# A change to a kernel

A Trainium2 kernel in raw Bass. Each change is traced through the code before it is run; then its result is given, and at the end why.

## The inputs

From the reference program:

~~~python
D_MODEL = 2048
BATCH = 1
SEQ = 256
DEPTH = 2
CHUNK = 64
N_META = 16
ROPE_THETA = 500000.0
NORM_EPS = 1e-5
N_A_LAYERS = DEPTH // 2
N_B_LAYERS = DEPTH - N_A_LAYERS
A_HEADS = 8
A_HEAD_DIM = D_MODEL // (2 * A_HEADS)
A_ROT = A_HEAD_DIM // 4
A_QBLOCK = 128
B_HEAD_DIM = 64
B_Q_HEADS = D_MODEL // B_HEAD_DIM
B_KV_HEADS = 4
B_GROUP = B_Q_HEADS // B_KV_HEADS
B_ROT = B_HEAD_DIM // 4
WINDOW = 128
WINDOW_CHUNKS = WINDOW // CHUNK
DEPTH_2 = 1
Q_BLOCK = 128
SB_HEAD_DIM = 128
SB_WIDTH = D_MODEL // 4
SB_HEADS = SB_WIDTH // SB_HEAD_DIM
FOX_HEAD_DIM = 128
FOX_WIDTH = D_MODEL // 4
FOX_HEADS = FOX_WIDTH // FOX_HEAD_DIM
RWKV_HEAD_DIM = 64
RWKV_WIDTH = D_MODEL // 2
RWKV_HEADS = RWKV_WIDTH // RWKV_HEAD_DIM
DECAY_LORA = 64
AAA_LORA = 64
GATE_LORA = 160
RWKV_IN = 3 * RWKV_WIDTH + DECAY_LORA + AAA_LORA + GATE_LORA
N_BRANCHES = 3
N_IN = 3 * SB_WIDTH + 3 * FOX_WIDTH + FOX_HEADS + RWKV_IN + N_BRANCHES * D_MODEL
D_FF = 4 * D_MODEL
RMS_EPS = 1e-6
def setup_inputs(seed=0):
    out = dict(first_inputs(seed))
    for name, value in second_inputs(seed + 1).items():
        if name != "x":
            out[name + "_2"] = value
    return out
def setup_inputs(seed=0):
    import zlib
    import numpy as np
    out = dict(_drawn_inputs(seed))
    spreads = {}
    factors = {'a_lambda_k2': 3.162,
     'a_subln': 4.431,
     'kv_norm': 8.0,
     'b_norm': 8.0,
     'b_sinks': 8.0,
     'rwkv_k_k_2': 51.884,
     'rwkv_ln_w_2': 2.737,
     'rwkv_ln_b_2': 25.241}
    for name, (base, spread) in spreads.items():
        noise = np.random.default_rng([zlib.crc32(name.encode()), seed]).standard_normal(out[name].shape)
        drawn = base * np.exp(spread * noise) if base else spread * noise
        out[name] = jnp.asarray(drawn.astype(out[name].dtype))
    for name, factor in factors.items():
        out[name] = (out[name] * factor).astype(out[name].dtype)
    return out
~~~

## The kernel

This version passes the check below. Parts that the changes do not touch are left out, as marked.

~~~python
from contextlib import ExitStack
import concourse.bass as bass
import numpy as np
from concourse import mybir
ALU = mybir.AluOpType
ACT = mybir.ActivationFunctionType
F32 = mybir.dt.float32
F32R = mybir.dt.float32r
AX = mybir.AxisListType
D = 2048
SEQ = 256
META = 16
NT = SEQ + META
KT = D // 128
# ... lines 15 to 18 left out
GROUPS_B = 4
SB_HEADS = 4
RW_TILES = 8
# ... lines 22 to 29 left out
TILES = [("a", 8 * HEADS_A), ("a_out", 16), ("kv", 4), ("b", 8 * GROUPS_B), ("b_out", 16), ("rw", 3),
         ("small", 4), ("fill", 8 * RW_TILES - 3), ("mix", 48), ("mix_out", 16), ("mlp", 2 * FF_TILES)]
# ... lines 32 to 36 left out
    at, n = {}, 0
    for name, size in sizes:
        at[name] = (n, n + size)
        n += size
    return at, n
P_AT, P_N = columns([(g, KT) for g in ("a", "kv", "b", "fin", "mix_pre", "mix_post", "mlp_pre", "mlp_post")]
                    + [("lam", 4), ("subln", 2), ("sinks", 32), ("mu_wa", 1), ("mu_g", 2), ("bf", 1),
                       ("rw", 10 * RW_TILES)])
# ... lines 45 to 51 left out
class Steps:
    def __init__(self, sem, names):
        self.sem, self.per = sem, len(names)
        self.at_ = {n: k + 1 for k, n in enumerate(names)}
        assert len(self.at_) == self.per
        self.now = 0
    def step(self, name):
        self.now += 1
        if self.at_[name] != self.now:
            raise ValueError(f"step {name} out of order, at {self.now}")
        self.now %= self.per
        return 1
    def at(self, name, i=0):
        return self.at_[name] + self.per * i
def ran(i):
    return not isinstance(i, int) or i >= 0
def repeat(eng, n, body):
    body(0)
# ... lines 70 to 75 stand in the diff
            return ctx.enter_context(nc.sbuf_tensor(name, shape, dtype))
        def sem(name):
# ... lines 78 to 88 left out
        with nc.sbuf_tensor("arena", [128, ARENA], F32) as arena:
            pass
        gh, gl = sb("gh", [128, KT, SEQ], F32R), sb("gl", [128, KT, SEQ], F32R)
        PAIR = 2 * KT * SEQ
        ps = ctx.enter_context(nc.psum_tensor("ps", [128, 8, 512], F32))
# ... lines 94 to 111 left out
        hi_done, lo_done, tile_done = sem("hi_done"), sem("lo_done"), sem("tile_done")
# ... lines 113 to 115 left out
        def phase(name, **steps):
            return {e: Steps(sem(f"{name}_{e}"), s.split()) for e, s in steps.items()}
        def done(phase_name, t, i=0, per=0):
            return FIRST[phase_name] + t + 1 + per * i
        def round_weights(act, phase_name, t, i=0, per=0):
            m = FIRST[phase_name] + t
            if m >= N_TILES:
                return
            act.wait_ge(raw_in[m % 2], 32 * (m // 2 + 1) + 16 * per * i)
            if m >= 2:
                act.wait_ge(tile_done, m - 1 + per * i)
            nc.scalar.activation(wh[:, m % 2, :, :].rearrange("p a b -> p (a b)"),
# ... lines 128 to 134 stand in the diff
            for acc, rh, rl, kts in parts:
# ... lines 136 to 141 stand in the diff
                                     start=False, stop=False)
            for acc, rh, rl, kts in parts:
                for kt in kts:
                    if kt % 8 == 0:
                        pe.wait_ge(lo_done, 2 * q + kt // 8 + 1 + 2 * per * i)
                    ins = nc.tensor.matmul(acc[0:m, 0:n], wl[:, slot, kt, 0:m], rh[:, kt, 0:n],
                                           start=False, stop=(kt == kts[-1]))
            return ins
        ALL = range(KT)
        def first(i, t, split):
            return split if isinstance(i, int) and i == 0 and t == 0 else None
        def mm(o, lhsT, rhs, start=True, stop=True):
            return nc.tensor.matmul(o, lhsT, rhs, start=start, stop=stop)
        class Split:
            def __init__(self, name, src, pair, n):
                self.src, self.pair, self.n = src, pair, n
                s = phase(name, a="h0 h1 h2 h3", v="l0 l1 l2 l3")
                self.A, self.V = s["a"], s["v"]
            def act(self, eng, V, written):
                for k in range(4):
                    f = slice(4 * k, 4 * k + 4)
                    eng.wait_ge(V.sem, V.at(written[k]) if isinstance(written[k], str) else written[k])
                    nc.scalar.activation(self.pair[0][:, f, 0:self.n], self.src[:, f, 0:self.n], ACT.Copy)\
                        .then_inc(self.A.sem, self.A.step(f"h{k}"))
            def dve(self, eng, quarters=range(4)):
                for k in quarters:
                    f = slice(4 * k, 4 * k + 4)
                    eng.wait_ge(self.A.sem, self.A.at(f"h{k}"))
# ... lines 170 to 172 left out
        class Norm:
            def __init__(self, name, src, n, eps_col, outs, residual=None, written=None, after=None):
                self.written, self.after = written, after
                self.src, self.n, self.eps_col, self.outs, self.residual = src, n, eps_col, outs, residual
                s = phase(name, a="sq0 sq1 sq2 sq3 root", t="s0 s1 s2 s3",
                          v="var rstd " + " ".join(
                              f"o{k}_{kt}" + (f" r{kt - 4}" if residual is not None and kt >= 4 else "")
# ... lines 180 to 186 left out
            def act(self, eng):
                for k in range(4):
                    if self.after is not None and k >= 2:
                        round_weights(eng, self.after, k - 2)
                    if self.written is not None:
                        eng.wait_ge(self.written[0].sem, self.written[1][k])
                    if k >= 2:
                        eng.wait_ge(self.T.sem, self.T.at(f"s{k - 2}"))
# ... lines 195 to 197 left out
                eng.wait_ge(self.V.sem, self.V.at("var"))
# ... lines 199 to 203 left out
            def pe(self, eng):
                for k in range(4):
                    eng.wait_ge(self.A.sem, self.A.at(f"sq{k}"))
# ... lines 207 to 211 left out
            def dve(self, eng):
                n, V = self.n, self.V
                eng.wait_ge(self.T.sem, self.T.at("s3"))
# ... lines 215 to 217 left out
                eng.wait_ge(self.A.sem, self.A.at("root"))
                nc.vector.reciprocal(self.rstd, self.rstd)\
                    .then_inc(V.sem, V.step("rstd"))
                eng.wait_ge(V.sem, V.at("rstd"))
                def residual(kt):
                    eng.wait_ge(V.sem, V.at(f"o0_{kt}"))
                    x = self.residual[:, kt, 0:n]
                    nc.vector.tensor_tensor(x, x, self.outs[0][1][:, kt, 0:n], ALU.add)\
                        .then_inc(V.sem, V.step(f"r{kt}"))
                for k, (gain, dst, split) in enumerate(self.outs):
                    if k:
                        eng.wait_ge(self.outs[k - 1][2].V.sem, self.outs[k - 1][2].V.at("l3"))
                    for kt in range(KT):
                        nc.vector.scalar_tensor_tensor(
                            out=dst[:, kt, 0:n], in0=self.src[:, kt, 0:n], scalar=p(gain, kt), in1=self.rstd,
                            op0=ALU.mult, op1=ALU.mult)\
                            .then_inc(V.sem, V.step(f"o{k}_{kt}"))
                        if self.residual is not None and kt >= 4:
                            residual(kt - 4)
                        if split is not None and kt % 4 == 3 and kt > 3:
                            eng.wait_ge(V.sem, V.at(f"o{k}_{kt - 4}"))
                            split.dve(eng, range(kt // 4 - 1, kt // 4))
                    if split is not None:
                        eng.wait_ge(V.sem, V.at(f"o{k}_{KT - 1}"))
# ... lines 242 to 245 left out
        class Product:
# ... lines 247 to 250 left out
            def pe(self, eng):
                def body(i):
                    for t in range(8):
                        if ran(i if t >= 4 else i - 1):
                            eng.wait_ge(self.V.sem, self.V.at(f"t{(t - 4) % 8}", i if t >= 4 else i - 1))
                        tile(eng, self.units, t, i, 8, [(ps[:, t % 4, :], *self.rhs, ALL)], self.n,
                             ready=first(i, t, self.split))\
                            .then_inc(tile_done, 1)
# ... lines 259 to 264 left out
            def dve(self, eng):
                def body(i):
                    for t in range(8):
                        eng.wait_ge(tile_done, done(self.units, t, i, 8))
                        o = self.dst[:, bass.ds(8 * i + t, 1), 0:self.n]
                        acc = ps[:, t % 4:t % 4 + 1, 0:self.n]
                        if self.add:
                            nc.vector.tensor_tensor(o, acc, o, ALU.add)\
                                .then_inc(self.V.sem, self.V.step(f"t{t}"))
                        else:
                            nc.vector.tensor_copy(o, acc)\
                                .then_inc(self.V.sem, self.V.step(f"t{t}"))
# ... lines 277 to 310 left out
        def attn_a_pe(pe):
            A, T, V = SA["a"], SA["t"], SA["v"]
            qk, v, p0, p1, pm = fa["qk"], fa["v"], fa["p0"], fa["p1"], fa["pm"]
            def body(i):
                for t in range(6):
                    if t == 0:
                        if ran(i - 1):
                            pe.wait_ge(V.sem, V.at("vm", i - 1))
# ... lines 319 to 326 left out
                    tile(pe, "a", t, i, 8, [(ps[:, t % 4, :], hh, hl, ALL)], NT,
                         ready=first(i, t, split_a)).then_inc(tile_done, 1)
# ... lines 329 to 359 left out
                for t in (6, 7):
                    pe.wait_ge(A.sem, A.at(f"qk{t - 4}", i))
                    tile(pe, "a", t, i, 8, [(ps[:, t % 4, :], hh, hl, ALL)], NT).then_inc(tile_done, 1)
# ... lines 363 to 387 left out
        def attn_a_act(act):
            A, T, V = SA["a"], SA["t"], SA["v"]
            def body(i):
                for t in range(4):
                    act.wait_ge(tile_done, done("a", t, i, 8))
                    if ran(i - 1):
                        act.wait_ge(T.sem, T.at("scores", i - 1))
                    nc.scalar.activation(fa["qk"][:, t, :], ps[:, t, 0:NT], ACT.Copy)\
                        .then_inc(A.sem, A.step(f"qk{t}"))
                    round_weights(act, "a", t + 2, i, 8)
                for d in range(2):
                    act.wait_ge(tile_done, done("a", 4 + d, i, 8))
                    if ran(i - 1):
                        act.wait_ge(T.sem, T.at("vt", i - 1))
                    nc.scalar.activation(fa["vT"][:, d, :], ps[:, d, 0:NT], ACT.Copy)\
                        .then_inc(A.sem, A.step(f"v{d}"))
                    round_weights(act, "a", d + 6, i, 8)
                act.wait_ge(V.sem, V.at("nb", i))
                if ran(i - 1):
                    act.wait_ge(T.sem, T.at("wt", i - 1))
                def e(k, rows, o, s):
                    nc.scalar.activation(o, s, ACT.Exp, bias=st[0:rows, A_NB + k:A_NB + k + 1], scale=SCALE_A,
                                                accum_out=st[0:rows, A_RS + k:A_RS + k + 1])\
                        .then_inc(A.sem, A.step(f"e{k}"))
                for a in range(2):
                    e(a, 128, fa["p0"][:, a, :], ps[:, 4, 144 * a:144 * a + 144])
                for a in range(2):
                    e(2 + a, 128, fa["p1"][:, a, :], ps[:, 5 + a, 0:NT])
                for a in range(2):
                    e(4 + a, META, fa["pm"][0:META, a, :], ps[0:META, 4, 288 + META * a:288 + META * (a + 1)])
                for d in range(2):
                    act.wait_ge(tile_done, done("a", 6 + d, i, 8))
                    if ran(i - 1):
                        act.wait_ge(V.sem, V.at("og1", i - 1))
                    nc.scalar.activation(fa["ga"][:, d, :], ps[:, 2 + d, 0:NT], ACT.Silu)\
                        .then_inc(A.sem, A.step(f"g{d}"))
                    round_weights(act, "a", d + 8, i, 8)
                act.wait_ge(T.sem, T.at("wt", i))
                nc.scalar.activation(fa["wT"], ps[:, 4, 0:384], ACT.Copy)\
                    .then_inc(A.sem, A.step("wT"))
                act.wait_ge(T.sem, T.at("pv", i))
                nc.scalar.activation(fa["sqo"], ps[:, 6:8, 0:NT], ACT.Square)\
                    .then_inc(A.sem, A.step("sqo"))
                act.wait_ge(V.sem, V.at("var", i))
                nc.scalar.activation(fa["rstd"], fa["rstd"], ACT.Sqrt)\
                    .then_inc(A.sem, A.step("root"))
            repeat(act, HEADS_A, body)
        def attn_a_dve(dve):
# ... lines 436 to 441 left out
            def body(i):
# ... lines 443 to 471 left out
                nc.vector.tensor_copy(fa["v"][0:META, 2, :], ps[0:META, 0, 0:256])\
                    .then_inc(V.sem, V.step("vm"))
# ... lines 474 to 521 left out
        SK = phase("kv", a="c0 c1 c2 c3", t="vt",
                   v="shuf rsin rcos radd zero " + " ".join(f"k{g}_{h}" for g in range(4) for h in range(2)) + " v vm")
        fb = carve([("pair", PAIR), ("kd", 4, 2 * NT), ("vB", 3, 256), ("kv", 4, NT), ("sh", 2, NT)])
        def kv_pe(pe):
            for t in range(4):
                tile(pe, "kv", t, 0, 0, [(ps[:, t, :], hh, hl, ALL)], NT,
                     ready=first(0, t, split_kv)).then_inc(tile_done, 1)
            pe.wait_ge(SK["a"].sem, SK["a"].at("c3"))
# ... lines 530 to 535 left out
            ins\
                .then_inc(SK["t"].sem, SK["t"].step("vt"))
        def kv_act(act):
            for t in range(4):
                act.wait_ge(tile_done, done("kv", t))
                nc.scalar.activation(fb["kv"][:, t, :], ps[:, t, 0:NT], ACT.Copy)\
                    .then_inc(SK["a"].sem, SK["a"].step(f"c{t}"))
                round_weights(act, "kv", t + 2)
        def kv_dve(dve):
            V = SK["v"]
            swap = [r ^ 8 if r < 16 else r for r in range(32)]
            x, sh = fb["kv"][:, 0:2, :], fb["sh"]
            dve.wait_ge(SK["a"].sem, SK["a"].at("c1"))
# ... lines 549 to 566 left out
            dve.wait_ge(SK["t"].sem, SK["t"].at("vt"))
            nc.vector.tensor_copy(fb["vB"][:, 0:2, :], ps[:, 4, :].rearrange("p (a b) -> p a b", a=2))\
                .then_inc(V.sem, V.step("v"))
# ... lines 570 to 577 stand in the diff
                       for j in range(4)))
        f2 = carve([("pair", PAIR), ("kd", 4, 2 * NT), ("vB", 3, 256), ("q", 4, 256), ("sh", 4, 256), ("xc", 4, 256), ("kg", 2 * NT), ("vg", 3, 64),
                    ("sk", 8), ("p0", 2, 144), ("p1", 2, NT), ("wk0", 512), ("wk1", 256), ("wkm", 512),
                    ("gb", 4, 256), ("stb", 32)])
        B_MX, B_SM, B_NB, B_SN, B_RS, B_RR = 0, 4, 8, 12, 16, 20
        def attn_b_pe(pe):
# ... lines 584 to 595 stand in the diff
                        pe.wait_ge(V.sem, V.at(f"o{j - 1}", i))
                    else:
                        if ran(i - 1):
                            pe.wait_ge(V.sem, V.at("o3", i - 1))
                    for a in range(2):
# ... lines 601 to 606 left out
                        mm(o[:, 0:NT], q[:, j, 128:256], ka, stop=False)
                        mm(o[:, 192:256], c("low", 1), c("neg", 1), start=False, stop=False)
# ... lines 609 to 616 stand in the diff
                    for a in range(2):
                        nc.tensor.transpose(ps[:, 7, 256 * a:256 * a + 128], p0[:, a, 0:128], c("ident"))
                        nc.tensor.transpose(ps[:, 7, 256 * a + 128:256 * a + 256], p1[:, a, 0:128], c("ident"))
                        nc.tensor.transpose(ps[:, 4, 128 * a:128 * a + 128], p1[:, a, 128:256], c("ident"))
                        nc.tensor.transpose(ps[0:META, 5, 256 * a:256 * a + 128], p0[:, a, 128:144], c("ident"))
                        ins = nc.tensor.transpose(ps[0:META, 5, 256 * a + 128:256 * a + 256], p1[:, a, 256:NT],
# ... lines 623 to 628 stand in the diff
                        o = ps[64 * a:64 * a + 64, 6, :]
                        mm(o[:, 0:256], vg[0:META, 2, :], f2["wkm"][0:META, 256 * a:256 * a + 256], stop=False)
                        mm(o[:, 0:256], vg[:, 0, :], f2["wk0"][:, 256 * a:256 * a + 256], start=False, stop=False)
# ... lines 632 to 649 stand in the diff
                        act.wait_ge(T.sem, T.at(f"wt{j - 1}" if j else "wt3", i if j else i - 1))
                    for k in range(4):
                        o, s = ((f2["p0"][:, k, :], ps[:, 4, 144 * k:144 * k + 144]) if k < 2 else
                                (f2["p1"][:, k - 2, :], ps[:, 3 + k, 0:NT]))
                        nc.scalar.activation(o, s, ACT.Exp, bias=stb[:, B_NB + k:B_NB + k + 1], scale=SCALE_B,
                                                    accum_out=stb[:, B_RS + k:B_RS + k + 1])\
# ... lines 656 to 671 stand in the diff
            swap = [r ^ 8 if r < 16 else r for r in range(32)]
            cos = c("cos_b")[:, 0:256].unsqueeze(1).to_broadcast([128, 4, 256])
            sin = c("sin_b")[:, 0:256].unsqueeze(1).to_broadcast([128, 4, 256])
            dve.wait_ge(SK["v"].sem, SK["v"].at("vm"))
            def body(i):
                if ran(i - 1):
                    dve.wait_ge(T.sem, T.at("pv3", i - 1))
                nc.vector.tensor_copy(f2["kg"].unsqueeze(1), f2["kd"][:, bass.ds(i, 1), :])\
                    .then_inc(V.sem, V.step("kg"))
                nc.vector.tensor_copy(f2["vg"][:, 0:2, :], f2["vB"][:, 0:2, bass.ds(64 * i, 64)])\
                    .then_inc(V.sem, V.step("vg"))
                nc.vector.tensor_copy(f2["vg"][0:META, 2:3, :], f2["vB"][0:META, 2:3, bass.ds(64 * i, 64)])\
# ... lines 684 to 690 stand in the diff
                    .then_inc(V.sem, V.step("shuf"))
                dve.wait_ge(V.sem, V.at("shuf", i))
                nc.vector.tensor_tensor(f2["sh"], f2["sh"], sin, ALU.mult)\
                    .then_inc(V.sem, V.step("rsin"))
                dve.wait_ge(V.sem, V.at("rsin", i))
                nc.vector.tensor_tensor(f2["q"], f2["xc"], f2["sh"], ALU.add)\
                    .then_inc(V.sem, V.step("radd"))
                for j in range(4):
                    sink = f2["sk"][:, 2 * j:2 * j + 2].unsqueeze(1).to_broadcast([128, 2, 2])
# ... lines 700 to 717 left out
                    dve.wait_ge(A.sem, A.at(f"es{j}", i))
# ... lines 719 to 730 left out
                    nc.vector.tensor_copy(f2["wk1"], ps[:, 4, 0:256])\
                        .then_inc(V.sem, V.step(f"w1{j}"))
                    nc.vector.tensor_copy(f2["wkm"][0:META, :], ps[0:META, 5, :])\
                        .then_inc(V.sem, V.step(f"wm{j}"))
                    dve.wait_ge(T.sem, T.at(f"pv{j}", i))
                    dve.wait_ge(A.sem, A.at(f"g{j}", i))
# ... lines 737 to 743 stand in the diff
        split_mix = Split("split_mix", og, (hh, hl), SEQ)
        norm_mix = Norm("norm_mix", xT, SEQ, 1, [("mix_pre", og, split_mix)],
                        written=(norm_fin.V, [norm_fin.V.at(f"o0_{4 * k + 3}") for k in range(4)]))
        SR = phase("rw_in", a="r k v")
        SS = phase("rw_small", a="wa g0 g1 tanh sig0 sig1 f", v=" ".join(
# ... lines 749 to 755 left out
        ga = arena[:, ARENA - KT * SEQ:ARENA].rearrange("p (a b) -> p a b", a=KT)
        if 24 * 256 + 1024 + 12 * 512 + 384 + 10 + 896 > ARENA - KT * SEQ:
# ... lines 758 to 762 left out
        def rw_in_pe(pe):
            for t in range(3):
                tile(pe, "rw", t, 0, 0, [(ps[:, t, :], hh, hl, ALL)], SEQ,
                     ready=first(0, t, split_mix)).then_inc(tile_done, 1)
            for t, m in enumerate((128, SB_HEADS, 128, 32)):
                tile(pe, "small", t, 0, 0, [(ps[:, 3 + t, :], hh, hl, ALL)], SEQ, m=m).then_inc(tile_done, 1)
        def rw_in_act(act):
# ... lines 770 to 772 left out
            for t, n in enumerate("rkv"):
                act.wait_ge(tile_done, done("rw", t))
                nc.scalar.activation(raw_rkv[n], ps[:, t, 0:256], ACT.Copy)\
                    .then_inc(SR["a"].sem, SR["a"].step(n))
                round_weights(act, "rw", t + 2)
            act.wait_ge(tile_done, done("small", 0))
            nc.scalar.activation(zs[:, 0, :], ps[:, 3, 0:256], ACT.Copy)\
                .then_inc(A.sem, A.step("wa"))
            round_weights(act, "small", 2)
            round_weights(act, "small", 3)
            act.wait_ge(tile_done, done("small", 3))
# ... lines 784 to 799 left out
        def rw_in_dve(dve):
# ... lines 801 to 803 left out
            for k, (name, j, rows, ready) in enumerate((("mu_wa", 0, 128, "wa"), ("mu_g", 0, 128, "g0"),
                                                        ("mu_g", 1, 32, "g1"))):
                z = zs[0:rows, k, :]
                dve.wait_ge(SS["a"].sem, SS["a"].at(ready))
# ... lines 808 to 840 left out
        def fills(i):
            return 5 if isinstance(i, int) and i == RW_TILES - 1 else 8
        def fill(pe, i, parts):
            for part in parts:
                t, k = part // 6, part % 6
# ... lines 846 to 848 left out
                acc = ps[:, 6 + t % 2, 0:SEQ]
                if k == 0:
                    pe.wait_ge(hi_done, q + 1 + 8 * i)
                    if ran(i if t >= 2 else i - 1):
                        pe.wait_ge(SF["a"].sem, SF["a"].at(f"f{(t - 2) % 8}", i if t >= 2 else i - 1))
                if k < 4:
                    for kt in range(4 * k, 4 * k + 4):
                        mm(acc, wh[:, q % 2, kt, :], hh[:, kt, 0:SEQ], start=(kt == 0), stop=False)
                        mm(acc, wh[:, q % 2, kt, :], hl[:, kt, 0:SEQ], start=False, stop=False)
                else:
                    pe.wait_ge(lo_done, 2 * q + k - 3 + 16 * i)
                    for kt in range(8 * (k - 4), 8 * (k - 4) + 8):
                        ins = mm(acc, wl[:, q % 2, kt, :], hh[:, kt, 0:SEQ], start=False, stop=(kt == 15))
                    if k == 5:
                        ins.then_inc(tile_done, 1)
        def take(act, i, t):
            if t >= fills(i):
                return
            acc = ps[:, 6 + t % 2, 0:SEQ]
            if t < 5:
                round_weights(act, "fill", t + 2, i, 8)
                dst = fr["z"][:, bass.ds(i + 8 * t, 1), :] if t < 3 else ga[:, bass.ds(2 * i + t - 3, 1), :]
                nc.scalar.activation(dst, acc.unsqueeze(1), ACT.Copy)\
                    .then_inc(SF["a"].sem, SF["a"].step(f"f{t}"))
            else:
                act.wait_ge(tile_done, done("fill", t, i, 8))
                if t == 5:
                    act.wait_ge(SW["v"].sem, SW["v"].at("b1", i))
                if t == 7:
                    act.wait_ge(SW["t"].sem, SW["t"].at(f"y{NCH - 1}", i))
# ... lines 879 to 889 stand in the diff
            pe.wait_ge(SS["a"].sem, SS["a"].at("f"))
            def body(i):
                fill(pe, i, range(0, 5))
                pe.wait_ge(lora_in, 16 * i + 16)
                if ran(i - 1):
# ... lines 895 to 918 left out
                if ran(i - 1):
# ... lines 920 to 977 left out
                fill(pe, i, range(45, 46))
                pe.wait_ge(A.sem, A.at("sqy", i))
# ... lines 980 to 986 stand in the diff
            flat = "p a b -> p (a b)"
            def body(i):
                act.wait_ge(T.sem, T.at("lora", i))
                act.wait_ge(V.sem, V.at("mv", i))
                if ran(i - 1):
# ... lines 992 to 996 left out
                nc.scalar.activation(tmp["g"], ps[:, 2, 0:256], ACT.Copy)\
                    .then_inc(A.sem, A.step("g"))
                if not isinstance(i, int) or i < RW_TILES - 1:
# ... lines 1000 to 1019 left out
                nc.scalar.activation(fr["bT"].rearrange(flat), ps[:, 5, :], ACT.Copy, scale=-1.0)\
                    .then_inc(A.sem, A.step("bT"))
                nc.scalar.activation(fr["cT"].rearrange(flat), ps[:, 0, :], ACT.Copy)\
                    .then_inc(A.sem, A.step("cT"))
                nc.scalar.activation(fr["vT"].rearrange(flat), ps[:, 1, :], ACT.Copy)\
                    .then_inc(A.sem, A.step("vT"))
                take(act, i, 3)
                for b in lv:
                    act.wait_ge(T.sem, T.at(f"T{b}", i))
                    nc.scalar.activation(fr["vx"].rearrange(flat), ps[:, 2, :], ACT.Copy)\
# ... lines 1030 to 1032 left out
                for n in range(NCH):
                    act.wait_ge(T.sem, T.at(f"U{n}", i))
                    nc.scalar.activation(fr["U"], ps[:, 4, 0:128], ACT.Copy)\
# ... lines 1036 to 1041 left out
                nc.scalar.activation(tmp["enc"], tmp["ec"], ACT.Square)\
                    .then_inc(A.sem, A.step("sqy"))
                act.wait_ge(V.sem, V.at("gvar", i))
# ... lines 1045 to 1051 stand in the diff
            aq, bx, cx, vx = fr["aq"], fr["bx"], fr["cx"], fr["vx"]
            flat = "p a b -> p (a b)"
            r, k, v, kk, a, ec, enc, t1 = (tmp[n] for n in "r k v kk a ec enc t1".split())
# ... lines 1055 to 1069 left out
            def body(i):
                if ran(i - 1):
# ... lines 1072 to 1075 left out
                if ran(i - 1):
# ... lines 1077 to 1208 left out
                nc.vector.tensor_scalar(ec, ec, col(LN_W), col(LN_B), ALU.mult, ALU.add)\
                    .then_inc(V.sem, V.step("gl"))
                dve.wait_ge(V.sem, V.at("gl", i))
                nc.vector.tensor_tensor(ec, ec, fr["bon"], ALU.add)\
                    .then_inc(V.sem, V.step("gb"))
# ... lines 1214 to 1220 stand in the diff
        ST = phase("attn_z",
                   a="va vb abs exp ln relu ew ya fabs fexp fln frelu " + " ".join(f"x{k}" for k in range(8)),
                   t="v0 v1 z logw ya f wt yb",
                   v="sq_a sq_b l m0 m1 fb fl cum ncum mx0 mx1 nb rr " + " ".join(f"n{k}" for k in range(8)) + " wt yb")
# ... lines 1225 to 1228 left out
        def attn_z_pe(pe):
            A, T, V = ST["a"], ST["t"], ST["v"]
            pe.wait_ge(SF["a"].sem, SF["a"].at("f4", RW_TILES - 1))
            pe.wait_ge(SW["v"].sem, SW["v"].at("gy", RW_TILES - 1))
# ... lines 1233 to 1352 left out
        def attn_z_dve(dve):
# ... lines 1354 to 1356 left out
            dve.wait_ge(SF["a"].sem, SF["a"].at("f4", RW_TILES - 1))
# ... lines 1358 to 1414 left out
        def mix_pe(pe):
            A, V = SM["a"], SM["v"]
            pe.wait_ge(split_y.V.sem, split_y.V.at("l3"))
            def body(i):
                for t in range(4):
                    if t < 2:
                        if ran(i - 1):
                            pe.wait_ge(A.sem, A.at(f"sg{t}", i - 1))
                    else:
                        if ran(i - 1):
                            pe.wait_ge(V.sem, V.at(("mb1", "mc1")[t - 2], i - 1))
                    tile(pe, "mix", t, i, 6, [(ps[:, GATE_BANK[t], :], hh, hl, ALL)], SEQ).then_inc(tile_done, 1)
                for jj in range(2):
                    if jj:
                        pe.wait_ge(A.sem, A.at("sg3", i))
                    if ran(i - 1):
                        pe.wait_ge(V.sem, V.at(f"ma1" if jj else "mc0", i - 1))
                    tile(pe, "mix", 4 + jj, i, 6,
                         [(ps[:, BANK[jj][k], :], gh, gl, kts)
                          for k, kts in enumerate((range(0, 4), range(4, 8), range(8, 16)))], SEQ)\
                        .then_inc(tile_done, 1)
            repeat(pe, 8, body)
        def mix_act(act):
            act.wait_ge(SF["a"].sem, SF["a"].at("f4", RW_TILES - 1))
# ... lines 1439 to 1442 left out
            def body(i):
                for t in range(4):
                    act.wait_ge(tile_done, done("mix", t, i, 6))
                    if ran(i - 1):
                        act.wait_ge(SM["v"].sem, SM["v"].at("mc1", i - 1))
                    nc.scalar.activation(fm["sg"][:, t, :], ps[:, GATE_BANK[t], 0:256], ACT.Sigmoid)\
                        .then_inc(SM["a"].sem, SM["a"].step(f"sg{t}"))
                    round_weights(act, "mix", t + 2, i, 6)
                round_weights(act, "mix", 6, i, 6)
                round_weights(act, "mix", 7, i, 6)
            repeat(act, 8, body)
        def mix_dve(dve):
            V = SM["v"]
            dve.wait_ge(SG["a"].sem, SG["a"].at("s3"))
            def body(i):
                for jj in range(2):
                    dve.wait_ge(tile_done, done("mix", 4 + jj, i, 6))
                    dve.wait_ge(SM["a"].sem, SM["a"].at("sg3", i))
                    for k, n in enumerate("abc"):
                        gate = ga[:, bass.ds(2 * i + jj, 1), :] if k == 0 else \
                            fm["sg"][:, 2 * (k - 1) + jj:2 * (k - 1) + jj + 1, :]
                        nc.vector.tensor_tensor(fm["t" + n][:, jj:jj + 1, :],
                                                ps[:, BANK[jj][k]:BANK[jj][k] + 1, 0:256], gate, ALU.mult)\
                            .then_inc(V.sem, V.step(f"m{n}{jj}"))
                    dve.wait_ge(V.sem, V.at(f"mc{jj}", i))
                    ta = fm["ta"][:, jj:jj + 1, :]
                    nc.vector.tensor_tensor(ta, ta, fm["tb"][:, jj:jj + 1, :], ALU.add)\
                        .then_inc(V.sem, V.step(f"s{jj}"))
                    dve.wait_ge(V.sem, V.at(f"s{jj}", i))
                    nc.vector.tensor_tensor(og[:, bass.ds(2 * i + jj, 1), 0:256], ta,
                                                   fm["tc"][:, jj:jj + 1, :], ALU.add)\
                        .then_inc(V.sem, V.step(f"o{jj}"))
            repeat(dve, 8, body)
        split_m = Split("split_m", og, (hh, hl), SEQ)
        mix_out = Product("mix_out", "mix_out", (hh, hl), SEQ, og, add=False, split=split_m)
        norm_post = Norm("norm_post", og, SEQ, 1, [("mix_post", og, None)], residual=xT,
                         written=mix_out.written(), after="mlp")
        split_mlp = Split("split_mlp", og, (hh, hl), SEQ)
        norm_mlp = Norm("norm_mlp", xT, SEQ, 1, [("mlp_pre", og, split_mlp)],
                        written=(norm_post.V, [norm_post.V.at(f"r{4 * k + 3}") for k in range(4)]))
        SU = phase("mlp", a=" ".join(f"relu{t} hi{t}" for t in range(16)),
                   v=" ".join(f"sq{t} lo{t}" for t in range(16)) + " " + " ".join(f"d{t}" for t in range(16)))
        fu = carve([("pair", PAIR), ("r", 4, 256), ("sq", 4, 256)])
        def mlp_pe(pe):
            A, V = SU["a"], SU["v"]
            def body(i):
                for t in range(16):
                    if t >= 4:
                        pe.wait_ge(A.sem, A.at(f"relu{t - 4}", i))
                    elif ran(i - 1):
# ... lines 1493 to 1504 stand in the diff
            def body(i):
                if ran(i - 1):
                    round_weights(act, "mlp", 0, i, 32)
                if ran(i - 1):
                    round_weights(act, "mlp", 1, i, 32)
                for t in range(16):
                    act.wait_ge(tile_done, done("mlp", t, i, 32))
                    if t >= 4:
                        act.wait_ge(V.sem, V.at(f"sq{t - 4}", i))
                    elif ran(i - 1):
# ... lines 1515 to 1524 stand in the diff
        def mlp_dve(dve):
            A, V = SU["a"], SU["v"]
            def body(i):
                for t in range(16):
                    dve.wait_ge(A.sem, A.at(f"relu{t}", i))
                    sq, r_ = fu["sq"][:, t % 4, :], fu["r"][:, t % 4, :]
                    nc.vector.tensor_tensor(sq, r_, r_, ALU.mult)\
                        .then_inc(V.sem, V.step(f"sq{t}"))
                    dve.wait_ge(A.sem, A.at(f"hi{t}", i))
                    dve.wait_ge(V.sem, V.at(f"sq{t}", i))
                    nc.vector.tensor_tensor(gl[:, t, :], sq, gh[:, t, :].bitcast(F32), ALU.subtract)\
                        .then_inc(V.sem, V.step(f"lo{t}"))
                for t in range(16):
                    dve.wait_ge(tile_done, done("mlp", 16 + t, i, 32))
                    if ran(i - 1):
                        nc.vector.tensor_tensor(og[:, t, 0:256], ps[:, t % 4, 0:256], og[:, t, 0:256], ALU.add)\
                            .then_inc(V.sem, V.step(f"d{t}"))
                    else:
                        nc.vector.tensor_copy(og[:, t, 0:256], ps[:, t % 4, 0:256])\
                            .then_inc(V.sem, V.step(f"d{t}"))
            repeat(dve, 4, body)
        norm_out = Norm("norm_out", og, SEQ, 1, [("mlp_post", og, None)], residual=xT,
# ... lines 1547 to 1549 left out
        def _(sp):
# ... lines 1551 to 1559 left out
            with sp.Fori(1, N_TILES // 2) as i:
# ... lines 1561 to 1564 left out
            sp.dma_start(out, xT[:, :, 0:SEQ]).then_inc(out_in, 16)
# ... lines 1566 to 1662 left out
def constants():
# ... lines 1664 to 1675 left out
    pos = np.concatenate([np.arange(SEQ) + META, np.arange(META)]).astype(np.float32)
# ... lines 1677 to 1688 left out
    t["sel"] = np.repeat(np.eye(128)[:, 0:4], 128, axis=1)
# ... lines 1690 to 1693 left out
def lay_out(w):
    tiles = np.zeros((128, N_TILES, TILE), np.float32)
    n = 0
    def put(m):
        nonlocal n
        for k in range(0, m.shape[1], 128):
            cols = m[:, k:k + 128]
            c = cols.shape[1]
            tiles[:, n].reshape(128, 16, 128)[:, :, 0:c] = cols.reshape(16, 128, c).transpose(1, 0, 2)
            n += 1
    a, b, z = w["a_w_in"][0], w["b_w_in"][0], w["w_in_2"][0]
    for h in range(HEADS_A):
        for part in range(4):
            put(a[:, D * part + 256 * h:D * part + 256 * h + 256])
    for g in range(8):
# ... lines 1709 to 1719 stand in the diff
    def put_rkv(j):
        for q in range(3):
            c = IN_R + 1024 * q + 128 * j
            put(z[:, c:c + 128])
    put_rkv(0)
    put(z[:, wa:wa + 128])
    put(z[:, 3072:3076])
    put(z[:, wa + 128:wa + 288])
    for j in range(RW_TILES):
        for q in range(3):
            c = 128 * (j + 8 * q)
            put(z[:, c:c + 128])
        put(z[:, gates + 256 * j:gates + 256 * j + 256])
        if j < RW_TILES - 1:
# ... lines 1734 to 1739 left out
    for g in range(8):
        for part in (1, 2):
            c = gates + D * part + 256 * g
            put(z[:, c:c + 256])
        put(np.concatenate([w[f"w_branch_{k}_2"][0][:, 256 * g:256 * g + 256] for k in "abc"]))
    for g in range(8):
        put(w["w_out_2"][0][:, 256 * g:256 * g + 256])
    for b_ in range(4):
        f = slice(2048 * b_, 2048 * b_ + 2048)
        put(w["w_mlp_up_2"][0][:, f])
        put(w["w_mlp_down_2"][0][f, :])
# ... lines 1751 to 1770 left out
    for j in range(RW_TILES):
        f = slice(128 * j, 128 * j + 128)
        parts = [mu[0:1024], mu[1024:2048], mu[2048:3072]] + [
# ... lines 1774 to 1792 left out
~~~

## The check

Each version is built for the chip and then run in the instruction-level simulator with its race detector on. The run must end, and the outputs must be finite and agree with the reference within bounds. A version can fail by a data race, a semaphore race, a deadlock, NaN or inf, wrong values, a read of memory that it has not written, or a refusal by the build. The simulator fills memory that was never written with NaN and refuses most reads of bytes that still belong to an earlier tile. The race detector takes semaphore waits and drains, with what follows from them, as order. Queue order serves between TensorE's matmuls and transposes, except in the row-tile case below; on another engine it does not order a compute instruction's write after an earlier compute instruction's read, whatever the distance. It also counts as data races, when nothing orders them, two engines on one PSUM bank and 32-partition quadrant, reads included; two matmuls from different row tiles of one tiling mode into one bank and quadrant; and two Pool instructions in which different Q7 cores both read or both write the same 16 partitions, the cores being counted from each operand's start partition. A wait on an engine's compute instruction covers its earlier compute instructions. Most reads of SBUF or PSUM bytes last written under another tensor's name are refused, padding included.

## Change 1, to the kernel above

~~~diff
--- before.py
+++ after.py
@@ -70,6 +70,11 @@
     if n > 1:
         with eng.Fori(1, n) as i:
             body(i)
+def runs(eng, n, body):
+    body(0)
+    with eng.Fori(1, n - 1) as i:
+        body(i)
+    body(n - 1)
 def build(nc, w, x, params, consts, lora, out):
     with ExitStack() as ctx:
         def sb(name, shape, dtype=F32):
@@ -128,7 +133,7 @@
                                  raw[:, 2 * (m % 2):2 * (m % 2) + 2, :, :].rearrange("p a b c -> p (a b c)"),
                                  ACT.Copy)\
                 .then_inc(hi_done, 1)
-        def tile(pe, phase_name, t, i, per, parts, n, m=128, ready=None):
+        def tile(pe, phase_name, t, i, per, parts, n, m=128, ready=None, late=()):
             q = FIRST[phase_name] + t
             slot = q % 2
             pe.wait_ge(hi_done, q + 1 + per * i)
@@ -136,6 +141,9 @@
                 for kt in kts:
                     if ready is not None and kt % 4 == 0:
                         pe.wait_ge(ready.V.sem, ready.V.at(f"l{kt // 4}"))
+                    if kt == 12:
+                        for steps, count in late:
+                            pe.wait_ge(steps.sem, count)
                     nc.tensor.matmul(acc[0:m, 0:n], wh[:, slot, kt, 0:m], rh[:, kt, 0:n],
                                      start=(kt == kts[0]), stop=False)
                     nc.tensor.matmul(acc[0:m, 0:n], wh[:, slot, kt, 0:m], rl[:, kt, 0:n],
@@ -570,8 +578,11 @@
             nc.vector.tensor_copy(fb["vB"][0:META, 2, :], ps[0:META, 5, 0:256])\
                 .then_inc(V.sem, V.step("vm"))
         rounds = " ".join(f"R{j}" for j in range(4))
+        SQ = phase("b_q", a="q0 q1 q2 q3")["a"]
+        def final(i):
+            return isinstance(i, int) and i == GROUPS_B - 1
         SB = phase("attn_b",
-                   a="q0 q1 q2 q3 " + " ".join(f"e{j}_0 e{j}_1 e{j}_2 e{j}_3 es{j} g{j} wk{j}" for j in range(4)),
+                   a=" ".join(f"e{j}_0 e{j}_1 e{j}_2 e{j}_3 es{j} g{j} wk{j}" for j in range(4)),
                    t=" ".join(f"sc{j} wt{j} pv{j}" for j in range(4)),
                    v="kg vg vgm sk rcos shuf rsin radd " + " ".join(
                        f"ma{j} mb{j} sm{j} nb{j} sn{j} den{j} rr{j} p{j}_0 p{j}_1 p{j}_2 p{j}_3 w1{j} wm{j} o{j}"
@@ -584,12 +595,10 @@
             A, T, V = SB["a"], SB["t"], SB["v"]
             q, kg, vg, p0, p1 = f2["q"], f2["kg"], f2["vg"], f2["p0"], f2["p1"]
             pe.wait_ge(split_b.V.sem, split_b.V.at("l3"))
+            for t in range(4):
+                tile(pe, "b", t, 0, 0, [(ps[:, t, :], gh, gl, ALL)], SEQ).then_inc(tile_done, 1)
             pe.wait_ge(SK["v"].sem, SK["v"].at("vm"))
             def body(i):
-                for t in range(4):
-                    if ran(i - 1):
-                        pe.wait_ge(A.sem, A.at(f"g{t}", i - 1))
-                    tile(pe, "b", t, i, 8, [(ps[:, t, :], gh, gl, ALL)], SEQ).then_inc(tile_done, 1)
                 pe.wait_ge(V.sem, V.at("radd", i))
                 for j in range(4):
                     if j:
@@ -609,8 +618,18 @@
                         ins = mm(o[:, 0:64], c("high", 1), c("neg", 1), start=False)
                     ins\
                         .then_inc(T.sem, T.step(f"sc{j}"))
-                    pe.wait_ge(A.sem, A.at(f"q{j}", i))
-                    tile(pe, "b", 4 + j, i, 8, [(ps[:, j, :], gh, gl, ALL)], SEQ).then_inc(tile_done, 1)
+                    if j >= 2:
+                        pe.wait_ge(A.sem, A.at(f"g{j - 2}", i))
+                    elif ran(i - 1):
+                        pe.wait_ge(A.sem, A.at(f"g{j + 2}", i - 1))
+                    else:
+                        pe.wait_ge(SQ.sem, SQ.at(f"q{j}"))
+                    if final(i):
+                        tile(pe, "b", 4 + 8 * i + j, 0, 0, [(ps[:, j % 2, :], gh, gl, ALL)], SEQ)\
+                            .then_inc(tile_done, 1)
+                    else:
+                        tile(pe, "b", 4 + 2 * j, i, 8, [(ps[:, j % 2, :], gh, gl, ALL)], SEQ)\
+                            .then_inc(tile_done, 1)
                     pe.wait_ge(V.sem, V.at(f"p{j}_3", i))
                     if ran(i if j else i - 1):
                         pe.wait_ge(A.sem, A.at(f"wk{j - 1}" if j else "wk3", i if j else i - 1))
@@ -623,6 +642,13 @@
                                                   c("ident"))
                     ins\
                         .then_inc(T.sem, T.step(f"wt{j}"))
+                    if not final(i):
+                        if j >= 2:
+                            pe.wait_ge(SQ.sem, SQ.at(f"q{j - 2}", i + 1))
+                        else:
+                            pe.wait_ge(SQ.sem, SQ.at(f"q{j + 2}", i))
+                        tile(pe, "b", 5 + 2 * j, i, 8, [(ps[:, 2 + j % 2, :], gh, gl, ALL)], SEQ)\
+                            .then_inc(tile_done, 1)
                     pe.wait_ge(A.sem, A.at(f"wk{j}", i))
                     pe.wait_ge(V.sem, V.at(f"wm{j}", i))
                     for a in range(2):
@@ -632,18 +658,17 @@
                         ins = mm(o[:, 128:256], vg[:, 1, :], f2["wk1"][:, 128 * a:128 * a + 128], start=False)
                     ins\
                         .then_inc(T.sem, T.step(f"pv{j}"))
-            repeat(pe, GROUPS_B, body)
+            runs(pe, GROUPS_B, body)
         def attn_b_act(act):
             A, T, V = SB["a"], SB["t"], SB["v"]
             stb = f2["stb"]
+            act.wait_ge(SK["v"].sem, SK["v"].at("vm"))
+            for t in range(4):
+                act.wait_ge(tile_done, done("b", t))
+                nc.scalar.activation(f2["q"][:, t, :], ps[:, t, 0:256], ACT.Copy)\
+                    .then_inc(SQ.sem, SQ.step(f"q{t}"))
+                round_weights(act, "b", t + 2)
             def body(i):
-                for t in range(4):
-                    act.wait_ge(tile_done, done("b", t, i, 8))
-                    if ran(i - 1):
-                        act.wait_ge(T.sem, T.at("sc3", i - 1))
-                    nc.scalar.activation(f2["q"][:, t, :], ps[:, t, 0:256], ACT.Copy)\
-                        .then_inc(A.sem, A.step(f"q{t}"))
-                    round_weights(act, "b", t + 2, i, 8)
                 for j in range(4):
                     act.wait_ge(V.sem, V.at(f"sn{j}", i))
                     if ran(i if j else i - 1):
@@ -656,16 +681,27 @@
                             .then_inc(A.sem, A.step(f"e{j}_{k}"))
                     nc.scalar.activation(stb[:, B_SN:B_SN + 4], stb[:, B_SN:B_SN + 4], ACT.Exp)\
                         .then_inc(A.sem, A.step(f"es{j}"))
-                    act.wait_ge(tile_done, done("b", 4 + j, i, 8))
+                    if final(i):
+                        act.wait_ge(tile_done, done("b", 4 + 8 * i + j))
+                    else:
+                        act.wait_ge(tile_done, done("b", 4 + 2 * j, i, 8))
                     if ran(i - 1):
                         act.wait_ge(V.sem, V.at(f"o{j}", i - 1))
-                    nc.scalar.activation(f2["gb"][:, j, :], ps[:, j, 0:256], ACT.Silu)\
+                    nc.scalar.activation(f2["gb"][:, j, :], ps[:, j % 2, 0:256], ACT.Silu)\
                         .then_inc(A.sem, A.step(f"g{j}"))
-                    round_weights(act, "b", j + 6, i, 8)
+                    if final(i):
+                        round_weights(act, "b", 6 + 8 * i + j)
+                    else:
+                        round_weights(act, "b", 6 + 2 * j, i, 8)
                     act.wait_ge(T.sem, T.at(f"wt{j}", i))
                     nc.scalar.activation(f2["wk0"], ps[:, 7, :], ACT.Copy)\
                         .then_inc(A.sem, A.step(f"wk{j}"))
-            repeat(act, GROUPS_B, body)
+                    if not final(i):
+                        act.wait_ge(tile_done, done("b", 5 + 2 * j, i, 8))
+                        nc.scalar.activation(f2["q"][:, j, :], ps[:, 2 + j % 2, 0:256], ACT.Copy)\
+                            .then_inc(SQ.sem, SQ.step(f"q{j}"))
+                        round_weights(act, "b", 7 + 2 * j, i, 8)
+            runs(act, GROUPS_B, body)
         def attn_b_dve(dve):
             A, T, V = SB["a"], SB["t"], SB["v"]
             stb, p0, p1 = f2["stb"], f2["p0"], f2["p1"]
@@ -684,7 +720,7 @@
                     .then_inc(V.sem, V.step("vgm"))
                 nc.vector.tensor_copy(f2["sk"], P[:, bass.ds(8 * i + P_AT["sinks"][0], 8)])\
                     .then_inc(V.sem, V.step("sk"))
-                dve.wait_ge(A.sem, A.at("q3", i))
+                dve.wait_ge(SQ.sem, SQ.at("q3", i))
                 nc.vector.tensor_tensor(f2["xc"], f2["q"], cos, ALU.mult)\
                     .then_inc(V.sem, V.step("rcos"))
                 nc.vector.stream_shuffle(f2["sh"], f2["q"], swap)\
@@ -737,7 +773,7 @@
                     nc.vector.tensor_tensor(og[:, bass.ds(4 * i + j, 1), 0:256], ps[:, 6:7, 0:256],
                                                    f2["gb"][:, j:j + 1, :], ALU.mult)\
                         .then_inc(V.sem, V.step(f"o{j}"))
-            repeat(dve, GROUPS_B, body)
+            runs(dve, GROUPS_B, body)
         split_bo = Split("split_bo", og, (hh, hl), SEQ)
         b_out = Product("b_out", "b_out", (hh, hl), SEQ, xT, add=True, split=split_bo)
         norm_fin = Norm("norm_fin", xT, SEQ, 0, [("fin", xT, None)], written=b_out.written(), after="rw")
@@ -879,11 +915,6 @@
                 nc.scalar.activation(raw_rkv["rkv"[t - 5]], acc, ACT.Copy)\
                     .then_inc(SF["a"].sem, SF["a"].step(f"f{t}"))
                 round_weights(act, "fill", t + 2, i, 8)
-        def runs(eng, body):
-            body(0)
-            with eng.Fori(1, RW_TILES - 1) as i:
-                body(i)
-            body(RW_TILES - 1)
         def rwkv_pe(pe):
             A, T, V = SW["a"], SW["t"], SW["v"]
             aq, bx, cx, vx, S = fr["aq"], fr["bx"], fr["cx"], fr["vx"], fr["S"]
@@ -980,7 +1011,7 @@
                 mm(ps[:, 1, 0:256], c("hones"), tmp["enc"])\
                     .then_inc(T.sem, T.step("var"))
                 fill(pe, i, range(46, 48))
-            runs(pe, body)
+            runs(pe, RW_TILES, body)
         def rwkv_act(act):
             A, T, V = SW["a"], SW["t"], SW["v"]
             pj = fr["pj"]
@@ -1045,7 +1076,7 @@
                 nc.scalar.activation(tmp["t1"], tmp["t1"], ACT.Sqrt)\
                     .then_inc(A.sem, A.step("root"))
                 take(act, i, 7)
-            runs(act, body)
+            runs(act, RW_TILES, body)
         def rwkv_dve(dve):
             A, T, V = SW["a"], SW["t"], SW["v"]
             pj = fr["pj"]
@@ -1214,7 +1245,7 @@
                 dve.wait_ge(V.sem, V.at("gb", i))
                 nc.vector.tensor_tensor(og[:, bass.ds(8 + i, 1), 0:256], ec.unsqueeze(1), fr["g"].unsqueeze(1), ALU.mult)\
                     .then_inc(V.sem, V.step("gy"))
-            runs(dve, body)
+            runs(dve, RW_TILES, body)
         fz = carve([("z", 24, 256), ("vv", 8, 256), ("p", 4, 384), ("q", 4, 384), ("u", 4, 384),
                     ("fs", 4, 256)])
         H4 = range(4)
@@ -1493,12 +1524,13 @@
                         pe.wait_ge(V.sem, V.at(f"d{t + 12}", i - 1))
                     tile(pe, "mlp", t, i, 32, [(ps[:, t % 4, :], hh, hl, ALL)], SEQ,
                          ready=first(i, t, split_mlp)).then_inc(tile_done, 1)
-                pe.wait_ge(A.sem, A.at("hi15", i))
-                pe.wait_ge(V.sem, V.at("lo15", i))
+                pe.wait_ge(A.sem, A.at("hi11", i))
+                pe.wait_ge(V.sem, V.at("lo11", i))
                 for t in range(16):
                     if t >= 4:
                         pe.wait_ge(V.sem, V.at(f"d{t - 4}", i))
-                    tile(pe, "mlp", 16 + t, i, 32, [(ps[:, t % 4, :], gh, gl, ALL)], SEQ).then_inc(tile_done, 1)
+                    tile(pe, "mlp", 16 + t, i, 32, [(ps[:, t % 4, :], gh, gl, ALL)], SEQ,
+                         late=() if t else ((A, A.at("hi15", i)), (V, V.at("lo15", i)))).then_inc(tile_done, 1)
             repeat(pe, 4, body)
         def mlp_act(act):
             A, V = SU["a"], SU["v"]
@@ -1515,10 +1547,10 @@
                         act.wait_ge(V.sem, V.at(f"sq{t + 12}", i - 1))
                     nc.scalar.activation(fu["r"][:, t % 4, :], ps[:, t % 4, 0:256], ACT.Relu)\
                         .then_inc(A.sem, A.step(f"relu{t}"))
-                    round_weights(act, "mlp", t + 2, i, 32)
                     act.wait_ge(A.sem, A.at(f"relu{t}", i))
                     nc.scalar.activation(gh[:, t, :], fu["r"][:, t % 4, :], ACT.Square)\
                         .then_inc(A.sem, A.step(f"hi{t}"))
+                    round_weights(act, "mlp", t + 2, i, 32)
                 for t in range(14):
                     round_weights(act, "mlp", t + 18, i, 32)
             repeat(act, 4, body)
@@ -1709,11 +1741,13 @@
         put(w["a_w_out"][0][:, 256 * g:256 * g + 256])
     for g in range(2):
         put(w["w_kv"][:, 256 * g:256 * g + 256])
+    put(b[:, 0:512])
     for g in range(GROUPS_B):
-        for part in range(2):
-            for k in range(2):
-                c = D * part + 512 * g + 256 * k
-                put(b[:, c:c + 256])
+        for j in range(4):
+            c = 512 * g + 128 * j
+            put(b[:, D + c:D + c + 128])
+            if g < GROUPS_B - 1:
+                put(b[:, c + 512:c + 640])
     for g in range(8):
         put(w["b_w_out"][0][:, 256 * g:256 * g + 256])
     wa, gates = IN_R + 3072, IN_R + 3072 + 288
~~~

### Trace

1. Hunks in order.
   - `runs(eng, n, body)` moves to module level: body(0), Fori(1, n-1), body(n-1).
   - `tile` gains `late`, whose waits stand before the kt == 12 matmuls of the hi loop.
   - Semaphore phase `b_q` (`SQ`, q0..q3) is new, `final(i)` is new, and q0..q3 leave `attn_b`'s a list.
   - PE: a prologue of four q tiles into banks 0-3. In body, gate tiles go to bank j%2 and next-group q tiles to bank 2+j%2.
   - ACT: the q copies move to a prologue and to the end of each j. Gates read bank j%2.
   - DVE: the q3 wait is on SQ.
   - rwkv calls pass RW_TILES.
   - MLP: PE waits hi11/lo11, then hi15/lo15 late. ACT rounds weights after hi{t}.
   - `lay_out`: b columns are reordered.

2. Tile indices. TILES gives b 32 tiles. Prologue: 0-3. Body i: gate 4+2j+8i, next q 5+2j+8i. At i=0 these are 4..11, at i=1 12..19, at i=2 20..27. Final i=3: 4+24+j = 28..31. The total is 32. Layout: q group 0 takes 4 tiles, then g/j pairs of gate and q(g+1), the last group 4 gates. This matches; `b[:, c+512:c+640]` is q head block 4(g+1)+j. The old order put q at 512g and gate at D+512g, so the columns agree.

3. Is weight rounding complete? Prologue rounds b+2..b+5. Body i rounds 6+2j+8i and 7+2j+8i: 6..13 at i=0, 14..21, 22..29. Final: 6+24+j = 30..33, where 32 and 33 are b_out 0 and 1. Tiles 0 and 1 come from kv t=2,3. All 32 are covered once, in order.

4. Does a rounding wait on a tile not yet issued? round(m) waits tile_done >= m-1, i.e. tile m-2 done. Gate j done is tile 4+2j, and rounding 6+2j needs just that. The PE's tile 5+2j needs hi of 5+2j, rounded after tile 3+2j was copied, so it is ready. No cycle arises there. For the final group, done 28+j precedes rounding 30+j. Closed.

5. Step order of the semaphores. SB["a"] per j: e0..e3, es, g, wk. Code issues exactly e, es, g, wk. SQ steps: prologue q0..q3, then q0..q3 per body i, landing at trip i+1. `SQ.at(q3,i)` at body i=0 is the prologue, value 4; at i=1 it is 8. Inside the Fori, `now` starts at 0 and returns to 0 after four.

6. PE bank waits. Gate j writes bank j%2.
   - j=0, i=0: bank 0 was read by q0's copy of the prologue; wait is SQ q0. Bank 1 similarly q1. i>0: bank 0 was last read by g2 of i-1; wait is g{2}. j>=2: g{j-2}. Good.
   - Next q j writes bank 2+j%2. j=0: last reader is q2 of trip i (`SQ.at("q2", i)`), prologue's at i=0, and at i=1 the copy issued in body 0 (value 4+3=7). at("q2",1)=3+4=7. Good. j>=2: q{j-2} at i+1: at i=0,j=2 at("q0",1)=5, the copy in body 0. Good.

7. Do other accesses touch banks 0-3 in attn_b? Scores go to 4, 5, 6 by the ACT's `ps[:, 4, ...]` and `ps[:, 3 + k, 0:NT]` for k=2,3, hence banks 5, 6. Transposes use 7, 4, 5; pv uses 6. Banks 0-3 are free of them.

8. Deadlock order per j. PE: scores, gate tile, wait p{j}_3, wt, next q tile, wait wk{j} and wm{j}, pv. ACT: wait sn{j}, exps, gate done, g, wt, wk, then q tile done, q copy. wk comes before the q tile wait, so PE's wait on wk{j} is met. PE's q tile at j waits q{j-2}, already behind ACT's trip j-2, whose requirements are tile 5+2(j-2). Met.
   PE's next body waits radd(i+1), DVE's wait is SQ q3 at i+1, from ACT's end of j=3. ACT's q copy needs only tile done. Met.

9. Does the q copy overwrite `f2["q"]` while scores still read it? Old code waited T sc3 at i-1. New copy at j in trip i writes q[:, j, :]. Readers in PE: scores at sc{j} use `q[:, j, ...]`. ACT has waited `wt{j}` in trip i, which follows sc{j} on the PE, so head j's read is over. Scores of later heads read other j slots. DVE readers: rcos and shuf of trip i read whole q, radd writes whole q. Those precede radd, which PE waited on before sc0; the ACT's wait on sn{j} also covers the DVE's earlier instructions. So WAW with radd is ordered.
   Is there a second reader of q of head j in the hidden lines 601 to 606? The printed one uses `q[:, j, 128:256]`; the others are not shown.

10. The prologue's ACT copy writes f2["q"]. `carve` puts both fb and f2 on the arena: pair, kd, vB, then q in f2 where fb has kv, sh. q (4x256) overlays fb kv (4x272 = 1088), while f2 sh (1024..2047) overlays the end of kv and fb sh. Readers and writers of kv: ACT's copies c0 to c3, DVE rope, kd, and PE's vt transposes. ACT now waits SK v "vm", the last DVE step, which itself follows vt. Ordered. Previously this wait came through PE's vm wait before the tiles; that PE wait now stands after the prologue tiles and the new ACT wait replaces it.

11. PE prologue writes banks 0-3 before waiting vm. Who else uses those banks? kv tiles banks 0-3 were copied by ACT c0..c3, and kv_pe waits c3. Then vt transposes go to banks 4 and 5, which `v` and `vm` read. Banks 0-3 after that: a norm/split for b runs between (split_b l3 awaited). The bank-4/5 readers `v` and `vm` are still awaited before the scores. Any norm PSUM bank is in a left-out line, but its work precedes `split_b` l3, which the PE awaits. Does ACT's vm wait close a cycle with PE's prologue? vm needs `vt`, issued in kv_pe beforehand; prologue tile 2 needs rounding b+2, which follows vm. No cycle.

12. DVE across trips: `radd` of trip i writes all of q after waiting SQ q3 at i, which follows every ACT write of that group, and after T pv3 at i-1, which covers the sc reads. `gb` reuse keeps its `o{j}` at i-1 wait. Removed PE waits `g{t}` guarded banks 0-3 only; the scores still wait `o3` at i-1.

13. After the last group, b_out writes banks 0-3 with `ready=split_bo`. l0 waits h0 on ACT, issued after g3, and an ACT completion wait covers the earlier Silu and copies. Ordered.

14. MLP down tile 16 writes bank 0, whose last reader is relu12. hi11 does not cover relu12; is that a bank race? `tile` first waits `hi_done` for mlp tile 16. That rounding is `round_weights(t + 2)` at t=14, now placed after hi14, so it covers relu12, relu13 and relu14. Tile 17 (bank 1) waits the rounding at t=15, after hi15, and so covers relu15 as well for bank 3. The race is closed by the `hi_done` wait.

15. MLP data. Tile 16 reads gh/gl kt 0-11 after hi11/lo11 and 12-15 after `late` hi15/lo15, which precede both the kt=12 hi matmuls and the wl loop. Later tiles follow on the PE queue. ACT's t=15 needs up tile 15, issued before, and sq11; no cycle. In the next trip ACT's hi0 waits up-tile 0, issued after all down tiles. The a and v step lists keep their order, since rounding steps neither.

16. `runs` for rwkv: all three printed calls carry RW_TILES, and `runs` is at module level before `build`. In `runs`, i is an int at 0 and 3, so `final(3)` is true and `final` is false for 0 and the loop register. Each of `SB`'s Steps objects closes a full cycle per body, and SQ has 4+4+4+0 steps. DVE's slices accept int 3.

17. Operands: Silu and Copy read PSUM and write SBUF fp32 as before; matmul outputs are one bank, 256 columns. One semaphore is added; the total cannot be formed from the printed lines.

18. Weighing: the riskiest new accesses are down tile 16 into bank 0, closed by the `hi_done` wait on a rounding placed after hi14, and the early overwrite of `f2["q"]`, closed by `act.wait_ge(T.sem, T.at(f"wt{j}", i))`. No fault was found; the forecast is that the version will pass.

Verdict before the run: it passes the check (chance of passing: 90 in 100).

### Result

The version passed the check.

## Why change 1 passed

A near version failed with a data race:

~~~text
RaceCondition: Single-core race (core 0)
WRITE(arena) without proper synchronization with prior op READ(arena) which is DVE instruction #300, but this WRITE is only synchronized with DVE instructions through #293.
Prior Instruction I-2286 : DVE TensorCopy out=[dt.float32@arena_set+1221648:[[18956, 64], [1, 272]]] in=[dt.float32@arena_set+11136:[[18956, 64], [1, 272]]]  update:S[kv_v]++1
Current Instruction I-413 : ACT Activation wait:S[tile_done]>=85 out=[dt.float32@arena_set+11136:[[18956, 128], [1, 256]]] in=[dt.float32@ps_set:[[4096, 128], [1, 256]], 0, 1, 0] func=ActivationFunctionType.Copy  update:S[b_q_a]++1
~~~

From that version to this one:

~~~diff
--- before.py
+++ after.py
@@ -663,4 +663,5 @@
             A, T, V = SB["a"], SB["t"], SB["v"]
             stb = f2["stb"]
+            act.wait_ge(SK["v"].sem, SK["v"].at("vm"))
             for t in range(4):
                 act.wait_ge(tile_done, done("b", t))
~~~

The weakest place is the start of `attn_b`. `fb` places `("kv", 4, NT)` where `f2` places `("q", 4, 256)`: 8192 for the pair, 2176 for `kd` and 768 for `vB` give offset 11136 in both.

Before the change, `pe.wait_ge(SK["v"].sem, SK["v"].at("vm"))` stood ahead of the first q tile, so the ACT copy's wait on `tile_done` inherited the end of `kv_dve`. The change issues four q tiles ahead of that PE wait. Of the DVE's work, tile completion then carries only `split_b`'s `l3` and what precedes it.

The near version lacks `act.wait_ge(SK["v"].sem, SK["v"].at("vm"))`. Its message names exactly this pair. I-413 is the ACT copy waiting for `tile_done` >= 85 (64 + 16 + 4 + 1, so q tile 0), writing at 11136 and incrementing `b_q_a`. I-2286 is a DVE copy reading 11136, signalling `kv_v`. It is DVE instruction #300, while the write is ordered only through #293.

The added line makes ACT wait for the last `kv_v` step, `vm`, so the earlier DVE reads are finished. The deciding rule is the checker's: semaphore waits give order, and a wait on an engine's compute instruction covers its earlier compute instructions. Later q overwrites are guarded by `T.at(f"wt{j}", i)`.

On a chip. No chip run of this version is shown, and a pass in the simulator leaves that open.

The trace in hindsight. The forecast was right. Step 10 decided it: it found q laid over `kv`, named the kd reads and closed them with the new ACT wait, the same pair as in the near version's message. Step 11 rightly found that this wait closes no cycle with the prologue. One detail of step 11 is misplaced: it has the norm and split for b run between the kv work and the prologue. The near version's PE also waited for `split_b`'s `l3`, yet its ACT write was ordered only through DVE #293, so `l3` comes before the `kd` copy #300 on the DVE; that is why `l3` could not stand in for `vm`. The step's conclusion holds. Step 9's other q readers, step 11's norm bank and step 17's semaphore total rest on left-out lines; the result settles these doubts for the simulator and build only.

To carry over. When matmul tiles are hoisted above a wait on another engine, check whether the engine that evacuates them inherited that wait through the tile's semaphore, and whether its destination overlays a buffer of the earlier phase that is still being read.
